# A change to a kernel

A Trainium2 kernel in Tile. Each change is traced through the code before it is run; then its result is given, and at the end why.

## The inputs

From the reference program:

~~~python
D_MODEL = 1024
BATCH = 1
SEQ = 128
DEPTH = 2
DEC_BATCH = 1
DEC_SEQ = 256
PAST_LEN = 128
GRID_W = 64
HEAD_DIM = 128
A_HEADS = 4
A_DK = 128
A_DV = 128
SHORT_CONV = 5
DELTA_CHUNK = 64
B_Q_HEADS = 4
B_KV_HEADS = 2
WINDOW = 128
ATTN_BLOCK = 128
C_HEADS = 4
C_DK = 128
C_DV = 256
GATE_RANK = 16
GATE_NORM = 16.0
GLA_CHUNK = 16
D_FF = 2816
ROPE_THETA = 10000.0
EPS = 1e-6
N_MOD = 9
N_EVEN = (DEPTH + 1) // 2
N_ODD = DEPTH // 2
EVEN_SIZES = (2 * A_HEADS * A_DK + A_HEADS * A_DV, A_HEADS * A_DV, 2 * A_HEADS, 2 * A_HEADS,
              B_Q_HEADS * HEAD_DIM, B_KV_HEADS * HEAD_DIM, B_KV_HEADS * HEAD_DIM)
EVEN_IN = sum(EVEN_SIZES)
EVEN_MIX = A_HEADS * A_DV + B_Q_HEADS * HEAD_DIM
ODD_SIZES = (C_HEADS * C_DK, C_HEADS * C_DK, C_HEADS * C_DV, C_HEADS * C_DV, 2 * GATE_RANK)
ODD_IN = sum(ODD_SIZES)
ODD_MIX = C_HEADS * C_DV
F32 = jnp.float32
kernel_name = 'hybrid_diffusion_deltanet_swa_gla_step'
~~~

The reference program's inputs, by name, type and shape:

~~~text
x_prompt: float32 [1, 128, 1024]
x_sample: float32 [1, 256, 1024]
state_delta: float32 [1, 1, 2, 4, 128, 128]
cache_k: float32 [1, 1, 128, 2, 128]
cache_v: float32 [1, 1, 128, 2, 128]
state_gla: float32 [1, 1, 2, 4, 128, 256]
c: float32 [1, 1024]
c_ctx: float32 [1024]
norm_g: float32 [2, 3, 1024]
ada_w: float32 [2, 1024, 9216]
ada_b: float32 [2, 9216]
ffn_w_gu: float32 [2, 2, 1024, 5632]
ffn_w_down: float32 [2, 2, 2816, 1024]
even_w_in: float32 [1, 1024, 3088]
even_conv: float32 [1, 5, 1536]
even_a_log: float32 [1, 2, 4]
even_dt_bias: float32 [1, 2, 4]
even_onorm: float32 [1, 128]
even_sink: float32 [1, 4]
even_w_out: float32 [1, 1024, 1024]
odd_w_in: float32 [1, 1024, 3104]
odd_w_gate: float32 [1, 2, 16, 512]
odd_gate_bias: float32 [1, 2, 512]
odd_onorm: float32 [1, 256]
odd_w_out: float32 [1, 1024, 1024]
final_g: float32 [1024]
~~~

## The kernel

This version passes the check below. Parts that the changes do not touch are left out, as marked.

~~~python
from contextlib import ExitStack
from itertools import chain
import concourse.bass as bass
import concourse.tile as tile
from concourse import mybir
from concourse._compat import with_exitstack
F32 = mybir.dt.float32
F32R = mybir.dt.float32r
BF16 = mybir.dt.bfloat16
U32 = mybir.dt.uint32
AF = mybir.ActivationFunctionType
ALU = mybir.AluOpType
AX = mybir.AxisListType
PSUM = bass.MemoryType.PSUM
D = 1024
KD = 8
NP = 128
NS = 256
T = NP + NS
TC = T + 2
# ... lines 21 to 26 stand in the diff
        pool = lambda name, bufs, **kw: ctx.enter_context(tc.tile_pool(name=name, bufs=bufs, **kw))
        self.const = pool("const", 1)
        self.ring = pool("ring", 3)
        self.adar = pool("adar", 2)
# ... lines 31 to 33 left out
        self.tmp = pool("tmp", 2)
# ... lines 35 to 39 left out
    def name(self, s):
        self.n += 1
        return f"{s}{self.n}"
    def setup(self):
        nc, a = self.nc, self.a
        self.x = self.keep.tile([128, KD, T], F32, tag="x", name="x")
        self.hh = self.keep.tile([128, KD, TC], F32R, name="hh")
        self.hl = self.keep.tile([128, KD, TC], F32R, name="hl")
# ... lines 48 to 63 left out
        self.ident = self.const.tile([128, 128], F32, name="ident")
# ... lines 65 to 77 left out
    def ada(self, c, pool=None):
        nc = self.nc
        ps = self.pa.tile([128, 512], F32, tag="pa", name=self.name("ada"))
        for k in range(KD):
            for gg in range(2):
                w = (pool or self.adar).tile([128, 1024], F32, tag="aw", name=self.name("aw"))
                nc.sync.dma_start(w, self.a["adaw"][c, k, gg])
                for g in range(2):
                    lo = 64 * gg + 32 * g
# ... lines 87 to 128 left out
    def split_w(self, src, n, to=None):
# ... lines 130 to 138 left out
        return self.nc.vector.tensor_tensor(lo, src, hi.bitcast(F32), op=ALU.subtract)
# ... lines 140 to 146 left out
    def proj(self, src, m=128):
        w = src if isinstance(src, tuple) else self.split_w(src, KD * m)
        p = self.acc.tile([128, 512], F32, tag="acc", name=self.name("acc"))
        self.products(p[0:m, 0:TC], w, self.hh, self.hl, KD, m, True, True)
        return p[0:m, 0:TC]
    def scaled(self, p, t=None):
        if t is None:
            t = self.tmp.tile([128, TC], F32, tag="tg", name=self.name("tg"))
        m = p.shape[0]
        self.nc.vector.tensor_tensor(t[0:m], p, self.rb[0:m], op=ALU.mult)
        return t
    def proj_to(self, dst, src):
        t = self.scaled(self.proj(src))
        for s, lo, hi in STREAMS:
            self.nc.scalar.activation(dst[:, lo:hi], t[:, lo:hi], AF.Identity, bias=t[:, T + s:T + s + 1])
    def bank(self, tag="ps"):
        if tag == "pa":
            return self.pa.tile([128, 512], F32, tag="pa", name=self.name("pa"))
        if tag == "acc":
            return self.acc.tile([128, 512], F32, tag="acc", name=self.name("acc"))
        return self.ps.tile([128, 512], F32, tag=tag, name=self.name(tag))
    def out_proj(self, src, mh, ml, gate, after=None, early={}):
# ... lines 169 to 186 left out
        for s, lo, hi in STREAMS:
            nc.scalar.activation(self.hh[:, k, lo:hi], self.x[:, k, lo:hi], AF.Copy, scale=self.gs[:, k, s:s + 1])
        for s, lo, hi in STREAMS:
# ... lines 190 to 193 left out
    def rsqrt(self, v):
        nc = self.nc
        shape = list(v.shape)
        r = self.small.tile(shape, F32, tag="rsq_r", name=self.name("rsq"))
        t = self.small.tile(shape, F32, tag="rsq_t", name=self.name("rsq"))
        nc.scalar.activation(t, v, AF.Sqrt)
        nc.vector.reciprocal(r, t)
        nc.vector.tensor_tensor(t, r, r, op=ALU.mult)
        nc.vector.tensor_tensor(t, t, v, op=ALU.mult)
        nc.vector.tensor_scalar(t, t, -0.5, 1.5, op0=ALU.mult, op1=ALU.add)
        nc.vector.tensor_tensor(r, r, t, op=ALU.mult)
        return r
    def square_tile(self, k):
# ... lines 207 to 210 left out
        sq = self.tmp.tile([128, T], F32, tag="sq", name=self.name("sq"))
# ... lines 212 to 228 left out
        dg = self.tmp.tile([128, 3, 128], F32, tag="sq", name=self.name("dg"))
# ... lines 230 to 238 left out
        for s, lo, hi in STREAMS:
# ... lines 240 to 242 left out
    def ffn(self, f, l, gate, after, side=iter(()), rows=None, skip=0):
# ... lines 244 to 294 left out
class Even:
# ... lines 296 to 298 left out
        self.after = after
    def t(self, shape, tag, bufs=1, dt=F32):
        return self.pool.tile(shape, dt, tag=tag, bufs=bufs, name=self.n.name(tag))
    def tl(self, shape, tag, bufs, dt=F32):
        return self.late.tile(shape, dt, tag=tag, bufs=bufs, name=self.n.name(tag))
    def weights(self):
        self.early = {}
        for j, tag, bufs in ((0, "LA", 6), (1, "LA", 6), (2, "LA", 6), (8, "XT", 2), (9, "BR", 2)):
            to = tuple(self.tl([128, 1024], tag, bufs, F32R) for _ in range(2))
            self.early[j] = self.n.split_w(self.a["evw"][j], 1024, to=to)
            yield
    def run(self, side):
        with self.n.tc.tile_pool(name="even", bufs=1) as self.pool:
            self.steps(side)
    def steps(self, side):
# ... lines 314 to 347 stand in the diff
        n.out_proj(a["evo"][0], self.mh, self.ml, gate, self.after)
    def load(self):
        n, nc, a = self.n, self.nc, self.a
        self.sm = self.t([128, 16 + 60 + 1 + 4], "sm")
# ... lines 352 to 355 left out
        self.tri = self.t([128, 2, 128], "tri")
        nc.sync.dma_start(self.tri, a["tri"])
# ... lines 358 to 362 left out
        nc.sync.dma_start(self.cm, a["cm"])
        row = [self.t([128, 12, 128], "mh"), self.t([128, 4, 128], "ml")]
        nc.sync.dma_start(row[0], a["row"][:, 0:12])
        nc.sync.dma_start(row[1], a["row"][:, 12:16])
# ... lines 367 to 404 stand in the diff
        ba = n.tmp.tile([16, T], F32, tag="sq", name=n.name("ba"))
        for s, lo, hi in STREAMS:
            nc.scalar.activation(ba[:, lo:hi], t[0:16, lo:hi], AF.Identity, bias=t[0:16, T + s:T + s + 1])
        p = n.bank()
        for b in range(3):
            nc.tensor.transpose(p[:, 16 * b:16 * b + 16], ba[:, 128 * b:128 * b + 128], n.ident[0:16, 0:16])
        self.ba = self.t([128, 3, 16], "ban")
        nc.vector.tensor_copy(self.ba, p[:, 0:48].rearrange("p (b c) -> p b c", b=3))
    def scalars(self):
        n, nc = self.n, self.nc
        sc = lambda name: self.t([128, 3, 8], name)
        bc = lambda v: v.unsqueeze(1).to_broadcast([128, 3, 8])
        V = nc.vector
        beta = sc("beta")
        nc.scalar.activation(beta, self.ba[:, :, 0:8], AF.Exp, scale=-1.0)
        V.tensor_scalar(beta, beta, 1.0, None, op0=ALU.add)
        V.reciprocal(beta, beta)
        x = sc("gx")
        V.tensor_tensor(x, self.ba[:, :, 8:16], bc(self.dtb), op=ALU.add)
        e = sc("ge")
        nc.scalar.activation(e, x, AF.Abs)
        nc.scalar.activation(e, e, AF.Exp, scale=-1.0)
        y = sc("gy")
        V.tensor_scalar(y, e, 2.0, None, op0=ALU.add)
        V.reciprocal(y, y)
        V.tensor_tensor(y, y, e, op=ALU.mult)
        y2 = sc("gy2")
        V.tensor_tensor(y2, y, y, op=ALU.mult)
        p = sc("gp")
        V.tensor_scalar(p, y2, 1.0 / 17, None, op0=ALU.mult)
        for i in range(15, 1, -2):
            V.scalar_tensor_tensor(p, p, 1.0 / i, y2, op0=ALU.add, op1=ALU.mult)
        V.scalar_tensor_tensor(p, p, 1.0, y, op0=ALU.add, op1=ALU.mult)
        V.tensor_scalar(x, x, 0.0, None, op0=ALU.max)
        V.scalar_tensor_tensor(p, p, 2.0, x, op0=ALU.mult, op1=ALU.add)
        ea = self.t([128, 8], "ea")
        nc.scalar.activation(ea, self.alog, AF.Exp)
        g = self.g = sc("g")
        V.scalar_tensor_tensor(g, p, -1.0, bc(ea), op0=ALU.mult, op1=ALU.mult)
        ps = n.bank()
        for d in range(2):
            nc.tensor.matmul(ps[:, 12 * d:12 * d + 12], self.tri[:, d], g[:, :, 4 * d:4 * d + 4], start=True, stop=True)
# ... lines 447 to 450 left out
        ngc = self.ngc = sc("ngc")
        V.tensor_scalar(ngc, gc, -1.0, None, op0=ALU.mult)
        gt = sc("ge")
        V.tensor_copy(gt, ps[:, 24:48].rearrange("p (b c) -> p b c", b=3))
        egc, self.ekd, self.egt = sc("gx"), sc("gy"), sc("gy2")
        self.egc = egc
        V.tensor_tensor(self.ekd, gt, gc, op=ALU.subtract)
# ... lines 458 to 463 stand in the diff
                sq = n.tmp.tile([128, TC], F32, tag="xg", name=n.name("sqk"))
                nc.scalar.activation(sq, self.qk[:, h, z, 0:TC], AF.Square)
                for b in range(3):
                    i = z * 12 + b * 4 + h
                    nc.tensor.matmul(ps[:, i:i + 1], sq[:, self.col(b)], n.ones[:, 0:1], start=True, stop=True)
        r2 = self.t([128, 24], "r2")
        V.tensor_scalar(r2, ps[:, 0:24], EPS, None, op0=ALU.add)
        self.qeps = self.t([128, 3, 4], "qeps")
        V.tensor_scalar(self.qeps.rearrange("p b h -> p (b h)"), r2[:, 12:24], 128 * EPS, None, op0=ALU.mult)
        r1 = n.rsqrt(r2[:, 0:12])
        V.tensor_tensor(r2[:, 0:12], r1, r1, op=ALU.mult)
        self.br, self.br2, self.nbe = sc("br"), sc("br2"), sc("nbe")
        hb = lambda v: v.rearrange("p (b h) -> p b h", b=3).unsqueeze(2).to_broadcast([128, 3, 2, 4])
        dd = lambda v: v.rearrange("p b (d h) -> p b d h", d=2)
# ... lines 478 to 516 stand in the diff
        Lc = self.t([128, 2, 12, 16], "asc", bufs=2)
        X = self.X16 = self.t([128, 2, 12, 16], "X16")
        V.tensor_copy(X.rearrange("p d m c -> p (d m) c"), self.cm[:, 4].unsqueeze(1).to_broadcast([128, 24, 16]))
        for d in range(2):
            c32 = n.tmp.tile([128, 12, 32], F32, tag="xg", name=n.name("c32"))
            for b in range(3):
                for z in range(4):
                    sl = slice(32 * z, 32 * z + 32)
                    V.tensor_copy(c32[sl, 4 * b:4 * b + 4], self.L[d, b][sl, :, sl])
            hi = n.tmp.tile([128, 12, 16], F32, tag="sq", name=n.name("hi"))
            mask = lambda z: self.cm[:, 2 * d + z].unsqueeze(1).to_broadcast([128, 12, 16])
            V.tensor_tensor(Lc[:, d], c32[:, :, 0:16], mask(0), op=ALU.mult)
            V.tensor_tensor(hi, c32[:, :, 16:32], mask(1), op=ALU.mult)
            V.tensor_tensor(Lc[:, d], Lc[:, d], hi, op=ALU.add)
        def span(t, k, w):
            lo = k if w == 1 else 0
            return bass.AP(t.tensor, t.offset + lo, [list(t.ap[0]), [192 + 15 - k - lo, 2], [16, 12],
                                                     [0 if w == 1 else 1, k + 1]])
        for k in range(15):
            p = n.bank()
            m = 12 * (k + 1)
            for d in range(2):
                e = 15 - k if d else k
                rhs = X[:, 1, :, 15 - k:16] if d else X[:, 0, :, 0:k + 1]
                nc.tensor.matmul(p[:, m * d:m * d + m], self.row[e], rhs,
                                 start=True, stop=True)
            u = n.tmp.tile([128, 2, 12, 16], F32, tag="sq", name=n.name("u"))
# ... lines 544 to 549 stand in the diff
        c = self.col(b)
        L, A = self.L[d, b], self.A[d, b]
        bank4 = lambda: n.bank().rearrange("p (h c) -> p h c", h=4)
        four = lambda v: v.unsqueeze(1).to_broadcast([128, 4, 128])
        XX = self.tl([128, 2, 4, 128], "XT", 2)
        X, XT = XX[:, 0], XX[:, 1]
        BR = self.tl([128, 2, 4, 128], "BR", 2)
        B, R = BR[:, 0], BR[:, 1]
        V.tensor_tensor(X.rearrange("p h (z c) -> p h z c", z=8),
                        self.X16[:, d, 4 * b:4 * b + 4].unsqueeze(2).to_broadcast([128, 4, 8, 16]),
                        self.bd.rearrange("p (z c) -> p z c", z=8).unsqueeze(1).to_broadcast([128, 4, 8, 16]),
                        op=ALU.mult)
        p = bank4()
        for h in range(4):
            nc.tensor.transpose(p[:, h], X[:, h], n.ident)
        nc.scalar.copy(XT, p)
        for s in range(2):
            p = bank4()
            for h in range(4):
                nc.tensor.matmul(p[:, h], L[:, h], XT[:, h], start=True, stop=True)
            V.tensor_tensor(B, p, four(self.lev[:, d, s]), op=ALU.mult)
            p = bank4()
            for h in range(4):
                nc.tensor.matmul(p[:, h], X[:, h], B[:, h], start=True, stop=True)
            V.tensor_tensor(XT, XT, p, op=ALU.subtract)
# ... lines 575 to 581 stand in the diff
        p = n.bank()[first, 0:256].rearrange("p (h c) -> p h c", h=4)
        for h in range(4):
            nc.tensor.matmul(p[:, h], L[last, h, first], XT[last, h, last], start=True, stop=True)
        nc.scalar.copy(B[first, :, 0:64], p)
        p = n.bank()[first, 0:256].rearrange("p (h c) -> p h c", h=4)
# ... lines 587 to 592 stand in the diff
        if b:
            p = bank4()
            for h in range(4):
                nc.tensor.matmul(p[:, h], self.qk[:, h, 0, c], S[:, h], start=True, stop=True)
            for h in range(4):
                V.scalar_tensor_tensor(R[:, h], p[:, h], self.nbe[:, b, 4 * d + h:4 * d + h + 1], R[:, h],
                                       op0=ALU.mult, op1=ALU.add)
# ... lines 600 to 602 left out
        W = self.t([128, 4, 128], "W", bufs=2)
        nc.scalar.copy(W, p)
        p = bank4()
        for h in range(4):
            nc.tensor.matmul(p[:, h], A[:, h], W[:, h], start=True, stop=True)
        o = self.ob.get(b)
        if o is None:
            o = self.ob[b] = self.t([128, 4, 128], f"ob{b}")
            nc.scalar.copy(o, p)
        else:
            V.tensor_tensor(o, p, o, op=ALU.add)
        if b:
            p = bank4()
            for h in range(4):
                nc.tensor.matmul(p[:, h], self.qk[:, h, 1, c], S[:, h], start=True, stop=True)
            for h in range(4):
                V.scalar_tensor_tensor(o[:, h], p[:, h], self.egc[:, b, 4 * d + h:4 * d + h + 1], o[:, h],
                                       op0=ALU.mult, op1=ALU.add)
        if b == 0 or b == 1 + d:
            p = bank4()
            for h in range(4):
                nc.tensor.transpose(p[:, h], self.qk[:, h, 0, c], n.ident)
            kd = R
            for h in range(4):
                nc.scalar.activation(kd[:, h], p[:, h], AF.Copy, scale=self.ekd[:, b, 4 * d + h:4 * d + h + 1])
# ... lines 628 to 630 left out
            if b:
                for h in range(4):
                    V.scalar_tensor_tensor(S[:, h], S[:, h], self.egt[:, b, 4 * d + h:4 * d + h + 1], p[:, h],
                                           op0=ALU.mult, op1=ALU.add)
            else:
# ... lines 636 to 653 stand in the diff
        if g == 0:
            self.att = {}
            self.rope = self.t([128, 2, NS], "rope")
            nc.sync.dma_start(self.rope, a["rope"])
            self.perm = self.t([128, 128], "perm")
            nc.sync.dma_start(self.perm, a["perm"])
            self.am = self.t([128, 2, 384], "am", dt=BF16)
            nc.sync.dma_start(self.am, a["am"])
            self.ck = self.t([128, 2, 128], "ck")
            nc.sync.dma_start(self.ck, a["ck"])
            self.cv = self.t([128, 2, 128], "cvv")
            nc.sync.dma_start(self.cv, a["cv"])
            self.nsink = self.t([128, 4], "nsink")
            V.tensor_scalar(self.nsink, self.sink, -1.0, None, op0=ALU.mult)
        hold = self.hold[:, 4 * T * g:4 * T * g + 4 * T]
# ... lines 669 to 674 stand in the diff
        for b in range(3):
            nc.tensor.transpose(p[:, 128 * b:128 * b + 128], vT[:, 128 * b:128 * b + 128], n.ident)
# ... lines 677 to 685 stand in the diff
            p = n.bank("acc")
            nc.tensor.matmul(p[:, 0:NS], self.perm, src, start=True, stop=True)
            rs = n.tmp.tile([128, NS], F32, tag="xg", name=n.name("rs"))
            V.tensor_tensor(rs, p[:, 0:NS], self.rope[:, 1], op=ALU.mult)
# ... lines 690 to 695 stand in the diff
        kT, qT, vn, kr, qr = self.att[g]
        if g == 0:
            self.mh = self.t([128, 4, T], "mh", dt=F32R)
            self.ml = self.t([128, 4, T], "ml", dt=F32R)
        scale = 128 ** -0.5
        for b in range(3):
            tok = slice(128 * b, 128 * b + 128)
            for i in range(2):
                h = 2 * g + i
                p = n.bank("acc")
                po = p[:, 384:512]
                nk = 3 if b else 1
                mx = self.t([128, 1], "amx", bufs=4)
                P = self.t([128, 384], "asc", bufs=2)
                if b:
                    nc.tensor.matmul(p[:, 0:NS], qr[:, i, 128 * b - 128:128 * b], kr, start=True, stop=True)
                    nc.tensor.matmul(p[:, NS:384], qT[:, i, tok], self.ck[:, g], start=True, stop=True)
                    sc = P
                    V.tensor_tensor(sc, p[:, 0:384], self.am[:, b - 1], op=ALU.add)
                    vv = [vn[:, 1], vn[:, 2], self.cv[:, g]]
                else:
                    nc.tensor.matmul(p[:, 0:128], qT[:, i, tok], kT[:, tok], start=True, stop=True)
                    sc = p[:, 0:128]
                    vv = [vn[:, 0]]
                V.reduce_max(mx, sc, axis=AX.X)
                V.tensor_scalar(mx, mx, -scale, self.nsink[:, h:h + 1], op0=ALU.mult, op1=ALU.min)
                den = self.t([128, 1], "aden", bufs=4)
                nc.scalar.activation(P[:, 0:128 * nk], sc, AF.Exp, scale=scale, bias=mx, accum_out=den)
                es = self.t([128, 1], "aes", bufs=4)
                nc.scalar.activation(es, self.sink[:, h:h + 1], AF.Exp, bias=mx)
                V.tensor_tensor(den, den, es, op=ALU.add)
                V.reciprocal(den, den)
                V.tensor_scalar(P[:, 0:128 * nk], P[:, 0:128 * nk], den, None, op0=ALU.mult)
                for j in range(nk):
                    nc.tensor.transpose(p[:, 128 * j:128 * j + 128], P[:, 128 * j:128 * j + 128], n.ident)
                PT = self.t([128, 384], "aPT", bufs=2)
                nc.scalar.copy(PT[:, 0:128 * nk], p[:, 0:128 * nk])
# ... lines 733 to 749 stand in the diff
class Odd:
    def __init__(self, n, o, late, after):
        self.n, self.o, self.late = n, o, late
        self.nc, self.a = n.nc, n.a
        self.after = after
    def t(self, shape, tag, bufs=1, dt=F32):
        return self.pool.tile(shape, dt, tag=tag, bufs=bufs, name=self.n.name(tag))
    def tl(self, shape, tag, dt=F32):
        return self.late.tile(shape, dt, tag=tag, bufs=1, name=self.n.name(tag))
    def weights(self):
        self.early = {}
        halves = [t[:, 1024 * i:1024 * i + 1024] for tag, k in (("Q", 2), ("S1", 2), ("vn", 3), ("mhl", 3))
                  for t in [self.tl([128, 1024 * k], tag, F32R)] for i in range(k)]
        for j in range(len(halves) // 2):
            self.early[j] = self.n.split_w(self.a["odw"][j], 1024, to=(halves[2 * j], halves[2 * j + 1]))
            yield
    def run(self, side):
        with self.n.tc.tile_pool(name="odd", bufs=1) as self.pool:
            self.steps(side)
    def steps(self, side):
        n = self.n
# ... lines 771 to 788 stand in the diff
        halves += [kq[:, 1024 * i:1024 * i + 1024] for i in range(2)]
        early = {i: n.split_w(self.a["odo"][1][i], 1024, to=(halves[2 * i], halves[2 * i + 1])) for i in range(2)}
        self.after(None)
        n.out_proj(self.a["odo"][1], self.mh[1], self.ml[1], gate, self.after, early)
    def operands(self, half):
        if half == 0:
            m = self.tl([128, 2, 4, T], "mhl", F32R)
            self.mh, self.ml = [m[:, 0]], [m[:, 1]]
        else:
            self.mh.append(self.t([128, 4, T], "G0", dt=F32R))
            self.ml.append(self.t([128, 4, T], "G1", dt=F32R))
        g = self.gate[half]
# ... lines 801 to 806 stand in the diff
        nc.sync.dma_start(self.tri, a["tri"])
        self.pair = self.t([128, 6, 32], "pair", dt=U32)
        nc.sync.dma_start(self.pair, a["pair"])
# ... lines 810 to 813 left out
    def decays(self):
# ... lines 815 to 817 left out
        t = n.scaled(n.proj(a["odlr"], 32))
        lr = self.t([33, T], "lr")
        nc.vector.memset(lr[32:33], 1.0)
        for s, lo, hi in STREAMS:
            nc.vector.tensor_scalar(lr[0:32, lo:hi], t[0:32, lo:hi], t[0:32, T + s:T + s + 1], None, op0=ALU.add)
        self.G = [self.t([128, 4, T], f"G{d}") for d in range(2)]
# ... lines 824 to 852 left out
    def project(self):
        n, a = self.n, self.a
        self.kq = self.t([128, 2, 4, T], "kq")
        self.k, self.q = self.kq[:, 0], self.kq[:, 1]
        for j in range(8):
            n.proj_to(self.kq[:, j % 2, j // 2], self.early.get(j) or a["odw"][j])
    def scores(self, half):
        n, nc = self.n, self.nc
        V = nc.vector
        if half == 0:
            self.A = self.t([128, 3, 4, 128], "A")
        W = 2 * T
        heads = slice(2 * half, 2 * half + 2)
        flat = lambda t: t[:, heads].rearrange("p h c -> p (h c)")
        gf, gb, k, q = flat(self.G[0]), flat(self.G[1]), flat(self.k), flat(self.q)
        kq = self.kq[:, :, heads].rearrange("p z h c -> p z (h c)")
        comp = self.t([128, 6, 32], "comp", bufs=2)
        pA = n.bank(), n.bank()
        pA = [p[:, 256 * i:256 * i + 256].rearrange("p (h c) -> p h c", h=2) for p, i in
              ((pA[0], 0), (pA[0], 1), (pA[1], 0))]
        def diag(ZK, ZQ):
            pv = n.bank()[:, 0:192].rearrange("p (m c) -> p m c", m=6)
            for h in range(2):
                for b in range(3):
                    for z in range(4):
                        lo = T * h + 128 * b + 32 * z
                        nc.tensor.matmul(pv[32 * z:32 * z + 32, 3 * h + b], ZK[:, lo:lo + 32], ZQ[:, lo:lo + 32],
                                         start=True, stop=True)
            return pv
        for li, s in enumerate((64, 32, 16, 8, 4, 2, 1)):
            m = W // (2 * s)
            E = self.t([128, 2, W], "D", bufs=2)
# ... lines 885 to 897 stand in the diff
            if s >= 32:
                for b in range(3):
                    for h in range(2):
                        lo = T * h + 128 * b
                        for z in range(2):
                            y = 1 - z if s == 64 else z
                            nc.tensor.matmul(pA[b][64 * z:64 * z + 64, h, 64 * y:64 * y + 64],
                                             DK[:, lo + 64 * z:lo + 64 * z + 64], DQ[:, lo + 64 * y:lo + 64 * y + 64],
                                             start=True, stop=True)
                    if s == 32:
                        nc.scalar.copy(self.A[:, b, heads], pA[b])
            else:
                if s == 16:
                    nc.scalar.activation(comp, diag(k, q), AF.Copy, scale=2.0)
                V.copy_predicated(comp, self.pair[:, li - 2].unsqueeze(1).to_broadcast([128, 6, 32]), diag(DK, DQ))
            yield
        for z in range(4):
# ... lines 915 to 921 stand in the diff
            vT = n.tmp.tile([128, T], F32, tag="xg", name=n.name("vT"))
            n.proj_to(vT, a["odw"][8 + j])
            p = n.bank("acc")
# ... lines 925 to 931 stand in the diff
        S = self.S
        self.Q = self.tl([128, 4, 2, 2, 128], "Q")
        for d in range(2):
            Q = self.Q[:, :, d]
            tok = slice(128, T)
            g = self.G[d][:, :, tok].rearrange("p h (b c) -> p h b c", b=2)
# ... lines 938 to 943 stand in the diff
            V.tensor_tensor(K, self.G[d][:, :, tok], self.tot[d][:, :, b:b + 1].to_broadcast([128, 4, 128]),
                            op=ALU.subtract)
            nc.scalar.activation(K, K, AF.Exp, scale=-1.0 / 16)
            V.tensor_tensor(K, K, self.k[:, :, tok], op=ALU.mult)
            p = n.bank("pa").rearrange("p (h c) -> p h c", h=4)
            for h in range(4):
                nc.tensor.transpose(p[:, h], K[:, h], n.ident)
            KN = self.t([128, 4, 128], "KN", bufs=2)
            nc.scalar.copy(KN, p)
            for hp in range(2):
                p = n.bank("pa").rearrange("p (h c) -> p h c", h=2)
                for i in range(2):
                    h = 2 * hp + i
                    nc.tensor.matmul(p[:, i], KN[:, h], self.vn[:, b, 256 * h:256 * h + 256], start=True, stop=True)
                if b:
                    for i in range(2):
                        h = 2 * hp + i
                        V.scalar_tensor_tensor(self.S1[:, d, h], S[:, d, h], self.et[d][:, h, b:b + 1], p[:, i],
                                               op0=ALU.mult, op1=ALU.add)
                else:
# ... lines 964 to 976 stand in the diff
        tok = slice(128 * b, 128 * b + 128)
        p = n.bank().rearrange("p (h c) -> p h c", h=2)
        for i in range(2):
            h = 2 * half + i
            ops = [(self.A[:, b, h], self.vn[:, b, 256 * h:256 * h + 256])]
            if b:
                for d in range(2):
                    ops.append((self.Q[:, h, d, b - 1], (self.S if b == 1 + d else self.S1)[:, d, h]))
            for j, (l, r) in enumerate(ops):
                nc.tensor.matmul(p[:, i], l, r, start=j == 0, stop=j == len(ops) - 1)
        ss = self.t([128, 2], "oss", bufs=2)
        o = self.t([128, 2, 256], "u", bufs=2)
        for i in range(2):
            nc.scalar.activation(o[:, i], p[:, i], AF.Square, accum_out=ss[:, i:i + 1])
        V.tensor_scalar(ss, ss, 1.0 / 256, 128 * EPS, op0=ALU.mult, op1=ALU.add)
        r = n.rsqrt(ss)
        for i in range(2):
            nc.scalar.activation(o[:, i], p[:, i], AF.Copy, scale=r[:, i:i + 1])
        p = n.bank().rearrange("p (e i c) -> p e i c", e=2, i=2)
        for i in range(2):
            for e in range(2):
                nc.tensor.transpose(p[:, e, i], o[:, i, 128 * e:128 * e + 128], n.ident)
# ... lines 999 to 1045 left out
    n.ffn(1, 0, 8, n.norm_after(1, 0, 0, 1), chain(range(26), ada(6)), rows=5)
# ... lines 1047 to 1060 left out
        nc.vector.tensor_tensor(y, y, rb.unsqueeze(1).to_broadcast([128, 2, T]), op=ALU.mult)
# ... lines 1062 to 1095 left out
def layouts(i):
# ... lines 1097 to 1120 left out
    conv = i["even_conv"][0].reshape(5, 3, 4, 128)[:, [1, 0, 2]]
    conv = np.concatenate([conv[:, 0:2].transpose(0, 2, 1, 3).reshape(5, 8, 128), conv[:, 2]], axis=1)
# ... lines 1123 to 1150 left out
    data = layouts({k: _np.asarray(v) for k, v in inputs.items()})
# ... lines 1152 to 1168 left out
~~~

## The check

Each version is built for the chip and then run in the instruction-level simulator with its race detector on. The run must end, and the outputs must be finite and agree with the reference within bounds. A version can fail by a data race, a semaphore race, a deadlock, NaN or inf, wrong values, a read of memory that it has not written, or a refusal by the build. The simulator fills memory that was never written with NaN and refuses most reads of bytes that still belong to an earlier tile. Tile gives a tile its slot at its first write; tiles of one tag take their slots in the order in which the code first writes them, while other ready work may be reordered; a deadlock over slots is found when the kernel is built.

## Change 1, to the kernel above

~~~diff
--- before.py
+++ after.py
@@ -21,6 +21,12 @@
 NF = 22
 EPS = 1e-6
 STREAMS = ((0, 0, NP), (1, NP, T))
+def take(order, steps, side):
+    for w in order:
+        next(side if w == "s" else steps[w], None)
+    for part in steps.values():
+        for _ in part:
+            pass
 class Net:
     def __init__(self, ctx, tc, a):
         self.ctx, self.tc, self.nc, self.a = ctx, tc, tc.nc, a
@@ -314,34 +320,20 @@
         n, a = self.n, self.a
         self.load()
         self.hold = n.spill()
-        self.project(range(8))
-        self.scalars()
-        for b in range(3):
-            self.prepare(b)
-        self.solve()
-        self.gates()
-        self.project(range(8, 12))
-        self.attention_inputs(0)
-        for j in range(8, 12):
-            self.conv(j)
-        self.turn_values()
         self.ob = {}
-        self.group(0, 0)
-        self.group(1, 0)
-        self.attention_inputs(1)
-        for d, b in ((0, 1), (1, 2), (0, 2), (1, 1)):
-            self.group(d, b)
-        on = [self.normed(b) for b in range(3)]
-        self.attention(0)
-        self.attention(1)
         gate = n.m(0, 5)
+        take("qqqqqqqqqDDpppGGGGxvvvvaaaaacccccchhkkiibbbbbjjAAAAAAmmnllnnBBBBBB", dict(
+            q=self.project_qk(), D=self.scalars(), p=self.prepare(), x=self.solve(), G=self.gates(),
+            v=self.project_v(), c=self.convolve_v(), a=self.attention_inputs(0), b=self.attention_inputs(1),
+            h=self.group(0, 0), i=self.group(1, 0), j=self.group(0, 1), k=self.group(1, 2), l=self.group(0, 2),
+            m=self.group(1, 1), n=self.norms(), A=self.attention(0), B=self.attention(1)), side)
         n.unspill()
         n.out_proj(a["evo"][1], self.mh, self.ml, gate)
         self.mh = self.t([128, 4, T], "mh2", dt=F32R)
         self.ml = self.t([128, 4, T], "v", dt=F32R)
         n.nc.scalar.activation(self.gate, self.gate, AF.Silu)
         for b in range(3):
-            self.merge(b, on[b])
+            self.merge(b)
         for _ in side:
             pass
         self.after(None)
@@ -367,38 +359,51 @@
         self.row = [row[k // 12][:, k % 12] for k in range(16)]
         self.S = self.t([128, 2, 4, 128], "S")
         nc.sync.dma_start(self.S, a["sdel"])
-    def project(self, blocks):
-        n, nc, a = self.n, self.nc, self.a
-        if 0 in blocks:
-            self.qk = self.t([128, 4, 2, TC + 4], "qk")
-            self.v = self.t([128, 4, TC + 4], "v")
-            for lo in (0, NP + 2, T + 4):
-                nc.vector.memset(self.qk[:, :, :, lo:lo + 2], 0.0)
-                nc.vector.memset(self.v[:, :, lo:lo + 2], 0.0)
-            self.write_strength()
-        for j in blocks:
-            t = n.scaled(n.proj(self.early.get(j) or a["evw"][j]))
-            c = self.qk[:, j // 2, j % 2] if j < 8 else self.v[:, j - 8]
-            for s, lo, hi in STREAMS:
-                nc.scalar.activation(c[:, lo + 2 + 2 * s:hi + 2 + 2 * s], t[:, lo:hi], AF.Identity,
-                                     bias=t[:, T + s:T + s + 1])
-            if j < 8:
-                self.conv(j)
+    def project_qk(self):
+        nc = self.nc
+        self.qk = self.t([128, 4, 2, TC + 4], "qk")
+        self.v = self.t([128, 4, TC + 4], "v")
+        for lo in (0, NP + 2, T + 4):
+            nc.vector.memset(self.qk[:, :, :, lo:lo + 2], 0.0)
+            nc.vector.memset(self.v[:, :, lo:lo + 2], 0.0)
+        self.write_strength()
+        yield
+        for j in range(8):
+            self.project(j)
+            self.conv(j)
+            yield
+    def project_v(self):
+        for j in range(8, 12):
+            self.project(j)
+            yield
+    def project(self, j):
+        n = self.n
+        t = n.scaled(n.proj(self.early.get(j) or self.a["evw"][j]))
+        c = self.columns(j)
+        for s, lo, hi in STREAMS:
+            self.nc.scalar.activation(c[:, lo + 2 + 2 * s:hi + 2 + 2 * s], t[:, lo:hi], AF.Identity,
+                                      bias=t[:, T + s:T + s + 1])
+    def columns(self, j):
+        return self.qk[:, j // 2, j % 2] if j < 8 else self.v[:, j - 8]
     def conv(self, j):
         n, nc = self.n, self.nc
-        c = self.qk[:, j // 2, j % 2] if j < 8 else self.v[:, j - 8]
+        c = self.columns(j)
         r = n.tmp.tile([128, TC], F32, tag="xg", name=n.name("cv"))
         nc.scalar.activation(r, c[:, 0:TC], AF.Copy, scale=self.convw[:, j, 0:1])
         for i in range(1, 5):
             nc.vector.scalar_tensor_tensor(r, c[:, i:i + TC], self.convw[:, j, i:i + 1], r, op0=ALU.mult, op1=ALU.add)
         nc.scalar.activation(c[:, 0:TC], r, AF.Silu)
-    def turn_values(self):
+    def convolve_v(self):
         n, nc = self.n, self.nc
+        for j in range(8, 12):
+            self.conv(j)
+            yield
         for b in range(3):
             p = n.bank().rearrange("p (h c) -> p h c", h=4)
             for h in range(4):
                 nc.tensor.transpose(p[:, h], self.v[:, h, self.col(b)], n.ident)
             nc.vector.tensor_copy(self.v[:, :, self.col(b)], p)
+        yield
     def write_strength(self):
         n, nc, a = self.n, self.nc, self.a
         t = n.scaled(n.proj(a["evba"], 16))
@@ -458,6 +463,7 @@
         nc.scalar.activation(self.ekd, self.ekd, AF.Exp)
         nc.scalar.activation(egc, gc, AF.Exp)
         nc.scalar.activation(self.egt, gt, AF.Exp)
+        yield
         ps = n.bank()
         for h in range(4):
             for z in range(2):
@@ -478,39 +484,41 @@
         V.tensor_tensor(dd(self.br), dd(beta), hb(r1), op=ALU.mult)
         V.tensor_tensor(dd(self.br2), dd(beta), hb(r2[:, 0:12]), op=ALU.mult)
         V.scalar_tensor_tensor(self.nbe, self.br2, -1.0, egc, op0=ALU.mult, op1=ALU.mult)
+        yield
     def col(self, b):
         lo = (0, 130, 258)[b]
         return slice(lo, lo + 128)
-    def prepare(self, b):
+    def prepare(self):
         n, nc = self.n, self.nc
         V = nc.vector
-        c = self.col(b)
-        if b == 0:
-            self.L, self.A = {}, {}
-        pk = []
-        for hp in range(2):
-            p = n.bank()
-            for i in range(2):
-                h = 2 * hp + i
-                nc.tensor.matmul(p[:, 256 * i:256 * i + 256], self.qk[:, h, 0, c], self.qk[:, h, :, c],
-                                 start=True, stop=True)
-            pk.append(p.rearrange("p (h z c) -> p h z c", h=2, z=2))
-        for d in range(2):
-            gr = n.bank().rearrange("p (h c) -> p h c", h=4)
-            for h in range(4):
-                nc.tensor.matmul(gr[:, h], self.g[:, b, 4 * d + h:4 * d + h + 1].to_broadcast([128, 128]),
-                                 self.tri[:, d], start=True, stop=True)
-            LA = self.tl([128, 2, 4, 128], "LA", 6)
-            L, A = self.L[d, b], self.A[d, b] = LA[:, 0], LA[:, 1]
-            for h in range(4):
-                nc.scalar.activation(L[:, h], gr[:, h], AF.Abs, bias=self.ngc[:, b, 4 * d + h:4 * d + h + 1])
-            nc.scalar.activation(L, L, AF.Exp, scale=-1.0)
+        self.L, self.A = {}, {}
+        for b in range(3):
+            c = self.col(b)
+            pk = []
             for hp in range(2):
-                V.tensor_tensor(A[:, 2 * hp:2 * hp + 2], pk[hp][:, :, 1], L[:, 2 * hp:2 * hp + 2], op=ALU.mult)
-            nc.vector.tensor_tensor(A, A, self.tri[:, d].unsqueeze(1).to_broadcast([128, 4, 128]), op=ALU.mult)
-            for h in range(4):
-                V.scalar_tensor_tensor(L[:, h], pk[h // 2][:, h % 2, 0], self.br2[:, b, 4 * d + h:4 * d + h + 1],
-                                       L[:, h], op0=ALU.mult, op1=ALU.mult)
+                p = n.bank()
+                for i in range(2):
+                    h = 2 * hp + i
+                    nc.tensor.matmul(p[:, 256 * i:256 * i + 256], self.qk[:, h, 0, c], self.qk[:, h, :, c],
+                                     start=True, stop=True)
+                pk.append(p.rearrange("p (h z c) -> p h z c", h=2, z=2))
+            for d in range(2):
+                gr = n.bank().rearrange("p (h c) -> p h c", h=4)
+                for h in range(4):
+                    nc.tensor.matmul(gr[:, h], self.g[:, b, 4 * d + h:4 * d + h + 1].to_broadcast([128, 128]),
+                                     self.tri[:, d], start=True, stop=True)
+                LA = self.tl([128, 2, 4, 128], "LA", 6)
+                L, A = self.L[d, b], self.A[d, b] = LA[:, 0], LA[:, 1]
+                for h in range(4):
+                    nc.scalar.activation(L[:, h], gr[:, h], AF.Abs, bias=self.ngc[:, b, 4 * d + h:4 * d + h + 1])
+                nc.scalar.activation(L, L, AF.Exp, scale=-1.0)
+                for hp in range(2):
+                    V.tensor_tensor(A[:, 2 * hp:2 * hp + 2], pk[hp][:, :, 1], L[:, 2 * hp:2 * hp + 2], op=ALU.mult)
+                nc.vector.tensor_tensor(A, A, self.tri[:, d].unsqueeze(1).to_broadcast([128, 4, 128]), op=ALU.mult)
+                for h in range(4):
+                    V.scalar_tensor_tensor(L[:, h], pk[h // 2][:, h % 2, 0], self.br2[:, b, 4 * d + h:4 * d + h + 1],
+                                           L[:, h], op0=ALU.mult, op1=ALU.mult)
+            yield
     def solve(self):
         n, nc = self.n, self.nc
         V = nc.vector
@@ -544,6 +552,7 @@
             uv = u.rearrange("p d m c -> p (d m c)")[:, 0:2 * m].rearrange("p (d m c) -> p d m c", d=2, m=12)
             V.tensor_tensor(uv, p[:, 0:2 * m].rearrange("p (d m c) -> p d m c", d=2, m=12), span(Lc, k, 1), op=ALU.mult)
             V.tensor_tensor(span(X, k, 0), span(X, k, 0), uv, op=ALU.subtract)
+        yield
     def group(self, d, b):
         n, nc = self.n, self.nc
         V = nc.vector
@@ -575,7 +584,7 @@
             p = bank4()
             for h in range(4):
                 nc.tensor.transpose(p[:, h], XT[:, h], n.ident)
-            nc.scalar.copy(X, p)
+            V.tensor_copy(X, p)
         first, last = slice(0, 64), slice(64, 128)
         if d:
             first, last = last, first
@@ -587,6 +596,7 @@
         for h in range(4):
             nc.tensor.matmul(p[:, h], X[first, h, first], B[first, h, 0:64], start=True, stop=True)
         nc.scalar.activation(XT[first, :, last], p, AF.Copy, scale=-1.0)
+        yield
         V.tensor_tensor(R, self.v[:, :, c], self.br[:, b, 4 * d:4 * d + 4].unsqueeze(2).to_broadcast([128, 4, 128]),
                         op=ALU.mult)
         S = self.S[:, d]
@@ -636,18 +646,20 @@
                 so = B
                 nc.scalar.copy(so, p)
                 nc.sync.dma_start(self.o["sdel"][d], so)
-    def normed(self, b):
+        yield
+    def norms(self):
         n, nc = self.n, self.nc
-        o = self.ob[b]
-        ss = self.t([128, 4], "oss", bufs=2)
-        junk = n.tmp.tile([128, 128], F32, tag="sq", name=n.name("junk"))
-        for h in range(4):
-            nc.scalar.activation(junk, o[:, h], AF.Square, accum_out=ss[:, h:h + 1])
-        nc.vector.scalar_tensor_tensor(ss, ss, 1.0 / 128, self.qeps[:, b], op0=ALU.mult, op1=ALU.add)
-        r = n.rsqrt(ss)
-        for h in range(4):
-            nc.vector.tensor_scalar(o[:, h], o[:, h], r[:, h:h + 1], None, op0=ALU.mult)
-        return o
+        for b in range(3):
+            o = self.ob[b]
+            ss = self.t([128, 4], "oss", bufs=2)
+            junk = n.tmp.tile([128, 128], F32, tag="sq", name=n.name("junk"))
+            for h in range(4):
+                nc.scalar.activation(junk, o[:, h], AF.Square, accum_out=ss[:, h:h + 1])
+            nc.vector.scalar_tensor_tensor(ss, ss, 1.0 / 128, self.qeps[:, b], op0=ALU.mult, op1=ALU.add)
+            r = n.rsqrt(ss)
+            for h in range(4):
+                nc.vector.tensor_scalar(o[:, h], o[:, h], r[:, h:h + 1], None, op0=ALU.mult)
+            yield
     def attention_inputs(self, g):
         n, nc, a = self.n, self.nc, self.a
         V = nc.vector
@@ -669,6 +681,7 @@
         kT = hold[:, 0:T]
         n.proj_to(kT, a["evw"][12 + 4 * g])
         nc.sync.dma_start(self.o["ck"][g], kT[:, 0:NP])
+        yield
         vT = n.tmp.tile([128, T], F32, tag="xg", name=n.name("avT"))
         n.proj_to(vT, a["evw"][13 + 4 * g])
         p = n.bank("acc")
@@ -677,9 +690,11 @@
         vn = hold[:, T:2 * T].rearrange("p (b c) -> p b c", b=3)
         nc.scalar.copy(vn, p[:, 0:T].rearrange("p (b c) -> p b c", b=3))
         nc.sync.dma_start(self.o["cv"][g], vn[:, 0])
+        yield
         qT = hold[:, 2 * T:4 * T].rearrange("p (i c) -> p i c", i=2)
         for i in range(2):
             n.proj_to(qT[:, i], a["evw"][14 + 4 * g + i])
+            yield
         kr = kT[:, NP:T]
         qr = self.t([128, 2, NS], "aqr", bufs=2)
         for dst, src in ((kr, kT[:, NP:T]), (qr[:, 0], qT[:, 0, NP:T]), (qr[:, 1], qT[:, 1, NP:T])):
@@ -690,6 +705,7 @@
             nc.vector.tensor_tensor(dst, src, self.rope[:, 0], op=ALU.mult)
             V.tensor_tensor(dst, dst, rs, op=ALU.add)
         self.att[g] = kT, qT, vn, kr, qr
+        yield
     def attention(self, g):
         n, nc = self.n, self.nc
         V = nc.vector
@@ -733,17 +749,19 @@
                 for j in range(nk):
                     nc.tensor.matmul(po, vv[j], PT[:, 128 * j:128 * j + 128], start=j == 0, stop=j == nk - 1)
                 n.split(self.mh[:, h, tok], self.ml[:, h, tok], po)
+                yield
     def gates(self):
         n, nc, a = self.n, self.nc, self.a
         self.gate = self.t([128, 4, T], "gate")
         for h in range(4):
             n.proj_to(self.gate[:, h], a["evw"][20 + h])
-    def merge(self, b, on):
+            yield
+    def merge(self, b):
         n, nc = self.n, self.nc
         p = n.bank().rearrange("p (h c) -> p h c", h=4)
         tok = slice(128 * b, 128 * b + 128)
         for h in range(4):
-            nc.tensor.transpose(p[:, h], on[:, h], n.ident)
+            nc.tensor.transpose(p[:, h], self.ob[b][:, h], n.ident)
         m = self.t([128, 4, 128], "W", bufs=2)
         nc.vector.scalar_tensor_tensor(m, p, self.onorm, self.gate[:, :, tok], op0=ALU.mult, op1=ALU.mult)
         n.split(self.mh[:, :, tok], self.ml[:, :, tok], m)
@@ -771,18 +789,10 @@
         self.load()
         self.decays()
         self.project()
-        scores = chain(self.scores(0), self.scores(1))
-        self.values(scores)
-        self.states()
-        self.gates(0, scores)
-        self.operands(0)
-        self.gates(1, scores)
-        for _ in scores:
-            pass
         gate = n.m(1, 5)
-        self.operands(1)
-        for _ in side:
-            pass
+        take("vTxxxvGvxxGvxvxxvvvxTTTTTxsGxGGxxOGxGxvGP", dict(
+            v=self.values(), x=chain(self.scores(0), self.scores(1)), T=self.states(),
+            G=chain(self.gates(0), self.gates(1)), O=self.operands(0), P=self.operands(1)), side)
         n.out_proj(self.a["odo"][0], self.mh[0], self.ml[0], gate)
         halves = [self.t([128, 1536], "D", 2, F32R)[:, 0:1024] for _ in range(2)]
         kq = self.t([128, 3072], "kq", 1, F32R)
@@ -801,6 +811,7 @@
         self.nc.scalar.activation(g, g, AF.Silu)
         for b in range(3):
             self.output(half, b)
+        yield
     def load(self):
         n, nc, a = self.n, self.nc, self.a
         self.tri = self.t([128, 2, 128], "tri")
@@ -885,13 +896,15 @@
             DK, DQ = E[:, 0], E[:, 1]
             v = lambda t: t.rearrange("p (m z c) -> p m z c", z=2, c=s)
             both = lambda d: bass.AP(E.tensor, E.offset + W * d, [list(E.ap[0]), [2 * s, m], [s - W if d else s + W, 2], [1, s]])
-            V.tensor_tensor(both(0), v(gf), v(gf)[:, :, 0:1, s - 1:s].to_broadcast([128, m, 2, s]), op=ALU.subtract)
-            V.tensor_tensor(both(1), v(gb), v(gb)[:, :, 1:2, 0:1].to_broadcast([128, m, 2, s]), op=ALU.subtract)
             if s > 1:
+                V.tensor_tensor(both(0), v(gf), v(gf)[:, :, 0:1, s - 1:s].to_broadcast([128, m, 2, s]), op=ALU.subtract)
+                V.tensor_tensor(both(1), v(gb), v(gb)[:, :, 1:2, 0:1].to_broadcast([128, m, 2, s]), op=ALU.subtract)
                 nc.scalar.activation(DK, DK, AF.Exp, scale=-1.0 / 16)
                 nc.scalar.activation(DQ, DQ, AF.Exp, scale=1.0 / 16)
                 V.tensor_tensor(E, E, kq, op=ALU.mult)
             else:
+                V.tensor_tensor(v(DQ)[:, :, 1], v(gf)[:, :, 1], v(gf)[:, :, 0], op=ALU.subtract)
+                V.tensor_tensor(v(DQ)[:, :, 0], v(gb)[:, :, 0], v(gb)[:, :, 1], op=ALU.subtract)
                 nc.scalar.activation(DQ, DQ, AF.Exp, scale=1.0 / 16)
                 V.tensor_tensor(DQ, DQ, q, op=ALU.mult)
                 DK = k
@@ -915,7 +928,7 @@
             sl = slice(32 * z, 32 * z + 32)
             V.tensor_copy(self.A[sl, :, heads, sl].rearrange("p b h c -> p h b c"),
                           comp[sl].rearrange("p (h b) c -> p h b c", h=2))
-    def values(self, side):
+    def values(self):
         n, nc, a = self.n, self.nc, self.a
         self.vn = self.tl([128, 3, 1024], "vn")
         for j in range(8):
@@ -925,7 +938,7 @@
             for b in range(3):
                 nc.tensor.transpose(p[:, 128 * b:128 * b + 128], vT[:, 128 * b:128 * b + 128], n.ident)
             nc.scalar.copy(self.vn[:, :, 128 * j:128 * j + 128], p[:, 0:T].rearrange("p (b c) -> p b c", b=3))
-            next(side, None)
+            yield
     def states(self):
         n, nc = self.n, self.nc
         V = nc.vector
@@ -938,6 +951,7 @@
             nc.scalar.activation(Q, g, AF.Exp, scale=1.0 / 16)
             V.tensor_tensor(Q, Q, self.q[:, :, tok].rearrange("p h (b c) -> p h b c", b=2), op=ALU.mult)
         self.S1 = self.tl([128, 2, 4, 256], "S1")
+        yield
         for d, b in ((0, 0), (1, 0), (0, 1), (1, 2)):
             tok = slice(128 * b, 128 * b + 128)
             K = self.t([128, 4, 128], "u", bufs=2)
@@ -964,13 +978,14 @@
                     so = self.t([128, 2, 256], "u", bufs=2)
                     nc.scalar.copy(so, p)
                     nc.sync.dma_start(self.o["sgla"][d, :, 2 * hp:2 * hp + 2], so)
-    def gates(self, half, side):
+            yield
+    def gates(self, half):
         n, nc, a = self.n, self.nc, self.a
         if half == 0:
             self.gate = [self.t([128, 4, T], tag) for tag in ("gate", "gate1")]
         for j in range(4):
             n.proj_to(self.gate[half][:, j], a["odw"][16 + 4 * half + j])
-            next(side, None)
+            yield
     def output(self, half, b):
         n, nc = self.n, self.nc
         V = nc.vector
~~~

### Trace

1. The hunks in order.
- `take` is added; it advances named generators by letter, then drains `steps.values()`.
- Even `steps`: direct calls become one order string, and `n.m(0, 5)` moves up. Touches the order of tags `LA`, `XT`, `BR`, `W`, `mh`, `asc`.
- `project` splits into `project_qk`, `project_v`, `project(j)`, `columns`; `turn_values` becomes `convolve_v`.
- `scalars`, `prepare`, `solve`, `group`, `norms`, `attention_inputs`, `attention`, `gates` gain yields; `merge` reads `self.ob[b]`.
- In `group`, the copy of `p` into `X` goes from ScalarE to VectorE.
- Odd `steps`: order string with one `s`, and `for _ in side: pass` is gone. `scores` skips `DK` at s = 1. `values`, `states`, `gates`, `operands` yield.

2. Even, letters against yields. `project_qk` yields 1 + 8 = 9 and the string has nine `q`. `D` 2 of 2, `p` 3, `G` 4, `x` 1, `v` 4, `a` 1+1+2+1 = 5. `c` yields 4 + 1 = 5 and gets at least five letters; a surplus `next(..., None)` on a finished generator returns None. Each group yields 2, `n` 3, each attention 3 blocks × 2 heads = 6. Nothing is left for the drain except generator tails, which are empty.

3. Do first reads follow writes? `qk`, `v` and the pads are made in the first `q`, and `write_strength` gives `self.ba` there, before `D` reads it. `D` part two squares the convolved `qk[:, h, z]`, after all nine `q`. `p` reads `self.g`, `ngc`, `br2`, all set by `DD`. `solve` reads `self.L[d, b]` for three b, set by `ppp`. `v` (blocks 8 to 11) precedes `c`, and `c` precedes `h`, which reads `self.v`. All names exist when read.

4. Early weights sit in `LA` (j = 0, 1, 2: six tiles), `XT` (j = 8) and `BR` (j = 9). `LA` is next written in `ppp`, after the `q` steps read j = 0..2. `XT` and `BR` are next written at `h`, after `vvvv` reads j = 8 and 9. No tag waits for a reader that comes later in the code.

5. Does running group (1,2) before (1,0) break the state? A group with b = 0 skips both `if b:` reads of `S` and stores `so = B`, so it does not touch `S`. For d = 1 the chain is (1,2) at `kk`, which updates `S` since b == 1 + d, then (1,1) at `mm`, which reads it. For d = 0 it is `jj` (0,1), then `ll` (0,2). The old order per direction is kept.

6. Accumulation into `ob`: `ob[0]` is created by `h`, added by `i`; `ob[2]` created by `k`, added by `l`; `ob[1]` created by `j`, added by `m`. Norms run b = 0 after `mm` (h, i done), then b = 1 and 2 after `ll`. Each block is normalised after both contributions. It is scaled in place, so `merge` reading `self.ob[b]` gets what `on[b]` held.

7. Attention starts before groups m and l. Its `mh` and `ml` tags were held by `row`, last read in `solve`, which ended at `x`. Sizes agree: 12·128 = 1536 = 4·384. `asc` was used by `Lc` in `solve` and is free. Attention takes `acc` banks, while groups take `ps` banks and `W`. The adjacent letters `hh`, `kk` and so on mean no other user of `XT` or `BR` comes between a group's halves. `hold` for g = 1 begins at 4·T, apart from g = 0, and `unspill` follows the last `B`. `ml` on tag `v` is allocated after every group.

8. `V.tensor_copy(X, p)`: fp32, PSUM in, SBUF out. The PSUM page of the Trainium skill lets VectorE read PSUM, and `V` is bound in `group`. Legal; Tile records the dependency as with any other engine.

9. Odd string, `x` steps: 3, 5, 6, 8, 9, 10, 11, 13, 14, 15. `scores(0)` yields 7 times. x8 copies its `comp` into `A` and goes into `scores(1)` at s = 64; x9 is s = 32; x14 is s = 1; x15 is the tail. The two `ps` banks of `pA` live from s = 64 to s = 32. For half 0 those are adjacent; for half 1, between x8 and x9, stand `vvv`. `values` uses `proj` (`acc`) and `n.bank("acc")`, never `ps`, so no slot cycle forms. `comp` has bufs = 2 and only two tiles exist.

10. `v`: eight precede the `TTTTT` run, so `vn` is whole when `states` multiplies by it. T1 writes `Q` from `G` and `q`, which `decays` and `project` made. T2 to T5 are the four (d, b) pairs; a sixth is empty.

11. `O` needs `A` half 0 (x8), `Q`, `S`, `S1`, `vn`, and `gate[0]`. Before `O` come G1..G5: four of `gates(0)`, and G5 enters `gates(1)`. `P` comes after x15 and G8, so `gate[1]` and `A` half 1 are complete. Its tags `G0`, `G1` still held the decays, last read at x13 (x14 reads them too, at s = 1); both precede `P`. `D` and `kq` are re-tiled for the weight halves only after `take`.

12. At s = 1, m = 768/2 = 384. Old `both(0)` with z = 1 gave DQ = gf[z1] − gf[z0]; `both(1)` with z = 0 gave DQ = gb[z0] − gb[z1]. The new lines give the same over views [128, 384, 1]. `E[:, 0]` is now unwritten; is it read? `DK = k` replaces it before `diag(DK, DQ)`, and the Exp and multiply touch only `DQ`. The NaN in that half stays unread.

13. Moved `n.m(0, 5)` and `n.m(1, 5)`: the body of `m` is left out. Both calls stood before the side work was drained, so they did not rely on it.

14. Side work in Odd: the old loop emptied `side`; the new string advances it once. If it held two or more items the rest would be lost, and modulation data would be missing later. The caller's line lies in left-out lines. The one printed pattern, `chain(range(26), ada(6))`, names a single ada index, which suits one advance, yet does not settle this call. In Even, `for _ in side` is still there.

15. Weighing. Orders, states, banks and tags all hold on the printed lines. The riskiest new access is the half-written `E` at s = 1, closed by `DK = k`; `P` on tags `G0` and `G1` is closed by x14 and x15 before it. The open point is the number of items in Odd's `side`, which no printed line contradicts. The forecast is that the version passes.

Verdict before the run: it passes the check (chance of passing: 83 in 100).

### Result

The version read memory that it had not written, or went out of bounds.

~~~text
RuntimeError: Attempt to read data for sbuf tensor mod_87 (id: 9) accessed memory that's uninitialized
~~~

## Trying a fix

Step 14 found this fault. `mod_87` is likely the modulation tile that Odd's `side` fills; the order string advances `side` once, and `take` drains only `steps.values()`. The rest must run before the code that reads what it writes. Even still drains its own `side`.

~~~diff
--- before.py
+++ after.py
@@ -794,4 +794,6 @@
             v=self.values(), x=chain(self.scores(0), self.scores(1)), T=self.states(),
             G=chain(self.gates(0), self.gates(1)), O=self.operands(0), P=self.operands(1)), side)
+        for _ in side:
+            pass
         n.out_proj(self.a["odo"][0], self.mh[0], self.ml[0], gate)
         halves = [self.t([128, 1536], "D", 2, F32R)[:, 0:1024] for _ in range(2)]
~~~

The loop writes the remaining modulation data before the gated projection, where the earlier kernel drained `side` too. No tag is added. The single `s` may leave a `pa` bank open, but every `T` step that does work, the printed `pa` user, comes before it. A second fault in the new orders could still be hidden; the counts of letters against yields speak against one. Chance of passing: 88 in 100.

The patched version passed the check.

The pass confirms that draining the rest of `side` before `out_proj` cures the fault; the patched version was not run on a chip, and the caller's `side` and the reading of `mod_87` as the modulation tile both rest on left-out lines. The patch keeps the order string and takes nothing from it, since change 1 did not run the remaining side work at all. More `s` letters in Odd's string could carry that work, with the drain kept behind them.

## Why change 1 failed

The deciding rule is in the code: `next(side, None)` runs a generator only to its next `yield`, and instructions after that stop are not traced unless something advances it again. Odd's string holds one `s`, and nothing drains `side` before `out_proj`. Before the change, Odd's `for _ in side: pass` protected the reads that follow. Tile can order only instructions that exist, so its dependencies cannot supply an absent write.

On a chip the write is missing as well, so the reader would take whatever bytes SBUF held.

The trace in hindsight. Step 14 reached the right place and closed it wrongly. It took the single index in `chain(range(26), ada(6))` to suit "one advance". An argument of `ada` is not a count of its yields, and that call belongs to the `ffn`, not to Odd. The same expression puts 26 items before `ada(6)`, a sign that side work is meant to be spread over many advances.

The step also took a `side` of only one item to be safe. Even a generator with a single `yield` needs a second `next` to run what follows it. Step 15 then weighed this as a point that "no printed line contradicts", when the diff itself had removed the guarantee.

Step 11 says that the decays were "last read at x13" and then adds x14. The last read by the scores is in x14, as its own bracket says. Step 7's "Sizes agree" holds only for `mh`: `row[1]` on tag `ml` holds 4·128 = 512 elements per partition against 4·384 = 1536, which is harmless because the slots of a tag are sized to its largest tile.

Step 12 speaks of NaN in the unwritten half of `E` at s = 1. The two slots of tag `D` held written tiles at the larger s, so that half would hold bytes of an earlier tile, and the simulator would refuse a read of it. The step's conclusion that the half stays unread holds.

To carry over. When a change replaces a generator's full drain with counted `next` calls, check for each generator, the side one included, that it is advanced past each write before the code that reads the result. A drain placed before those reads is the simplest way to ensure this.
